# Two-layer attention and gated MLP block with residuals and final norm

A Trainium2 kernel in raw Bass, and a series of changes to it. Each change is traced through the code, then its result is given.

The kernel walks one list of steps, `order`, on the scalar, vector and tensor engines, and each of them acts on the steps that concern it. Weights arrive by half in the three raw slots of `w_raw`; `act` rounds each quarter into `w_hi` with a `round` step (`first_round` for the first two) and `dve` writes the remainder into `w_lo` with a `rest` step (`first_rest` for the first two), over nine slots, so that the tensor engine can multiply high and low parts. Groups of products alternate between two pairs of PSUM banks and are evacuated as values, queries, keys, gates, gelu inputs or residual sums. For the first set of heads `dve` scales each bank into `tanh` before `act` copies it into `q_stack` or `k_twice`. Semaphores that only count, such as `xT_hi`, `hi_ready`, `lo_ready`, `heads_scaled` and `heads_high`, order everything across engines.

## The inputs

The reference program's inputs, by name, type and shape:

~~~text
x: float32 [1, 256, 1024]
norm_g: float32 [2, 1024]
final_norm_g: float32 [1024]
ab_w_in: float32 [1, 1024, 3584]
ab_w_out: float32 [1, 1024, 1024]
gmlp_ln_g: float32 [1, 512]
gmlp_ln_b: float32 [1, 512]
gmlp_w_s: float32 [1, 4, 128, 128]
gmlp_b_s: float32 [1, 4, 128]
c_w_in: float32 [1, 1024, 4096]
c_w_out: float32 [1, 1024, 1024]
~~~

## The kernel

This version passes the check below. Parts that the changes do not touch are left out, as marked.

~~~python
import math
from contextlib import ExitStack
import concourse.bass as bass
from concourse import mybir
from concourse.alu_op_type import AluOpType as ALU
P = 128
SEQ = 256
TILES = SEQ // P
D = 1024
CHUNKS = D // P
BLOCK = 512
HALF_CHUNKS = CHUNKS // 2
HEAD = 64
EVEN_HEADS = 8
ODD_HEADS = 16
HEADS_OF_SET = 8
GROUPS = 4
EPS = 1e-6
SCALE = HEAD ** -0.5
MASKED = -1e30
GELU_C = math.sqrt(2.0 / math.pi)
GELU_A = 0.044715
RAW_SLOTS = 3
SPLIT_SLOTS = 9
SOON, AHEAD, RATE, MOST_TURNS, LAG = 4, 13, 2.0, 5.0, 2
HEADS_AT = (
    ((10, 14, 19, 23),
     (7, 9, 10, 12, 14, 17, 19, 21),
     (3, 3, 6, 9, 10, 12, 13, 17)),
    ((9, 13, 15, 20),
     (5, 7, 9, 10, 13, 14, 15, 18),
     (3, 4, 6, 7, 10, 10, 13, 14)),
    ((8, 11, 14, 21),
     (4, 5, 8, 9, 11, 12, 14, 17),
     (3, 3, 4, 4, 9, 9, 13, 14)),
)
EVEN_AT = (
    (8, ("gelu_inner", 3)), (9, ("gelu_outer", 3)), (10, ("layer_norm", 0)), (13, ("layer_norm", 1)),
    (20, ("mix", 0)), (26, ("mix", 1)), (24, ("gating", 0)), (29, ("y_pair", 0)), (29, ("y_pair", 1)),
    (25, ("gelu_inner", 5)), (27, ("gelu_outer", 5)), (27, ("mix_u", 0)), (30, ("mix_u", 1)),
    (37, ("gating", 1)), (43, ("y_pair", 2)), (44, ("y_pair", 3)),
)
NORM_AT = (
    (-13, ("residual", 0, 0)), (-10, ("residual", 0, 1)), (-6, ("scale", 0)), (-3, ("hidden", 0)),
    (-2, ("residual", 1, 0)), (4, ("residual", 1, 1)), (5, ("scale", 1)), (12, ("hidden", 1)),
)
ODD_AT = (
    (1, ("gating", 2)), (4, ("y_pair", 4)), (7, ("y_pair", 5)), (19, ("gating", 3)), (21, ("y_pair", 6)),
    (22, ("y_pair", 7)),
)
END_AT = (
    (12, ("residual", 2, 0)), (11, ("residual", 2, 1)), (7, ("scale", 2)), (9, ("residual", 3, 0)),
)
ROWS_AT, WINDOWS_AT = (3, -1)
WARM = 9
def plan():
    halves, groups, items = [], [], []
    def whole(matrix, column, kind, place):
        g = len(groups)
        groups.append((kind, place))
        for part in range(2):
            h = len(halves)
            halves.append((matrix, part * HALF_CHUNKS, column))
            items.extend((g, h, q, None) for q in range(2))
    def output(matrix, parts):
        g = len(groups)
        groups.extend([("residual", 0), ("residual", 1)])
        for part in parts:
            h = len(halves)
            halves.extend((matrix, part * HALF_CHUNKS, c * BLOCK) for c in range(2))
            for tile in range(TILES):
                items.extend((g + tile, h + c, q, c) for c in range(2) for q in range(2))
    u, v, ga, q, k, vv, gb = (i * BLOCK for i in range(7))
    whole("even_in", vv, "value", 0)
    whole("even_in", q, "query", 0)
    whole("even_in", k, "key", 0)
    whole("even_in", v, "gelu", 1)
    whole("even_in", gb, "gate", 1)
    whole("even_in", u, "gelu", 0)
    whole("even_in", ga, "gate", 0)
    output("even_out", (1, 0))
    g, h = len(groups), len(halves)
    groups.extend([("value_tile", 0), ("value_tile", 1)])
    halves.extend(("odd_in", part * HALF_CHUNKS, 2 * D + c * BLOCK) for c in range(2) for part in range(2))
    for tile in range(TILES):
        items.extend((g + tile, h + i, q, i // 2) for i in range(4) for q in range(2))
    for c in range(2):
        whole("odd_in", c * BLOCK, "query", c)
        whole("odd_in", D + c * BLOCK, "key", c)
    for c in range(2):
        whole("odd_in", 3 * D + c * BLOCK, "gate", c)
    output("odd_out", (0, 1))
    return halves, groups, items
HALVES, GROUPS_OF_BANKS, ITEMS = plan()
FIRST_ODD = GROUPS_OF_BANKS.index(("value_tile", 0))
LAST_ITEM_OF_GROUP = {item[0]: n for n, item in enumerate(ITEMS)}
LAST_ITEM_OF_QUARTER = {2 * item[1] + item[2]: n for n, item in enumerate(ITEMS)}
VALUE_KINDS = ("value", "value_tile")
SPLIT_KINDS = ("query", "key")
def steps():
# ... lines 101 to 113 left out
    def at(position, *what):
        extra.setdefault(position, []).extend(what)
    def heads(heads_set, start):
        for stage, places in zip(("values", "transpose", "scores"), HEADS_AT[heads_set]):
            for n, place in enumerate(places):
                at(start + place, (stage, heads_set * len(places) + n))
# ... lines 120 to 130 left out
    for place, step in ODD_AT:
        at(2 * first_item[16] + place, step)
    end = 2 * len(ITEMS)
    for place, step in END_AT:
        at(end - place, step)
    first_use = {}
    for n, item in enumerate(ITEMS):
        first_use.setdefault(2 * item[1] + item[2], n)
    freed, turns, rounded = {}, 0.0, []
    for n, item in enumerate(ITEMS):
        if n >= 2:
            turns = min(turns + (RATE if item[3] is None else RATE / 2), MOST_TURNS)
        for half in range(2):
            while half == 0 and n >= 2 and split < 2 * len(HALVES):
                soon = first_use[split] <= n + SOON
                before = split - SPLIT_SLOTS
                if before >= 0 and freed.get(before, n) > n - 1:
                    break
                if not soon and (turns < 1.0 or first_use[split] > n + AHEAD):
                    break
                if split == 6:
                    out.append(("squares", 0))
                out.append(("round", split))
                rounded.append(split)
                split += 1
                turns = max(turns - 1.0, -1.0)
            lag = LAG + {12: 2, 13: 2, 14: 2, 15: 1}.get(n, 0)
            while rounded and (len(rounded) > lag or first_use[rounded[0]] <= n + 1):
                out.append(("rest", rounded.pop(0)))
            out.extend(extra.pop(2 * n + half, ()))
            out.append(("product", n, half))
        if LAST_ITEM_OF_QUARTER[2 * item[1] + item[2]] == n:
            freed[2 * item[1] + item[2]] = n
        g = item[0]
        if LAST_ITEM_OF_GROUP[g] == n and GROUPS_OF_BANKS[g][0] not in ("gelu", "residual"):
            out.append(("evacuate", g))
            if GROUPS_OF_BANKS[g][0] == "value":
                out.append(("rows_copy", 0))
    assert not extra, extra
    out.extend([("residual", 3, 1), ("scale", 3)])
    return out
def count_of_kind(kinds, group):
    return sum(k in kinds for k, _ in GROUPS_OF_BANKS[: group + 1])
def build(nc, x, x_turned, final_norm_g, ab_w_in, ab_w_out, gmlp_ln_g, gmlp_ln_b, gmlp_w_s, gmlp_b_s,
          c_w_in, c_w_out, out):
    fp32 = mybir.dt.float32
    fp32r = mybir.dt.float32r
    int32 = mybir.dt.int32
    ACT = mybir.ActivationFunctionType
    matrices = {"even_in": ab_w_in[0], "even_out": ab_w_out[0], "odd_in": c_w_in[0], "odd_out": c_w_out[0]}
    order = steps()
    x_tiles = x[0].rearrange("(t p) c -> t p c", p=P)
    out_tiles = out[0].rearrange("(t p) c -> t p c", p=P)
    N_HEADS = EVEN_HEADS + ODD_HEADS
    ctx = ExitStack()
    with ctx:
        def sb(name, shape, dtype=fp32):
            return ctx.enter_context(nc.sbuf_tensor(name, shape, dtype))
        def sem(name):
            return ctx.enter_context(nc.semaphore(name))
# ... lines 191 to 238 left out
        rel4 = gate[:, 0, 0, 0:2 * P].bitcast(int32)
        rel16 = gate[:, 0, 0, 2 * P:4 * P].bitcast(int32)
        rel_i = gate[:, 1, 0, 0:2 * P].bitcast(int32)
        n_held = gate[:, 1, 1, 0:2 * P]
        part_a = gate[:, 0, 1, 0:2 * P]
        part_b = gate[:, 0, 1, 2 * P:4 * P]
        in_window = gate[:, 1, 1, 2 * P:4 * P]
        banks = [ctx.enter_context(nc.psum_tensor(f"products{i}", [P, BLOCK], fp32)) for i in range(4)]
        score_banks = [ctx.enter_context(nc.psum_tensor(f"scores{i}", [P, BLOCK], fp32)) for i in range(2)]
        turn_bank = ctx.enter_context(nc.psum_tensor("turned", [P, BLOCK], fp32))
        value_bank = ctx.enter_context(nc.psum_tensor("attended", [P, BLOCK], fp32))
        w_loaded = [sem(f"w_loaded{i}") for i in range(RAW_SLOTS)]
        x_loaded = [sem(f"x_loaded{i}") for i in range(TILES)]
        gains_kept = sem("gains_kept")
        xT_loaded = [sem(f"xT_loaded{i}") for i in range(5)]
        xT_hi, xT_lo = sem("xT_hi"), sem("xT_lo")
        first_hi, first_lo = sem("first_hi"), sem("first_lo")
        first_squares = sem("first_squares")
        rstd_parts = sem("rstd_parts")
        ones_ready = sem("ones_ready")
        rows_turned, rows_ready = sem("rows_turned"), sem("rows_ready")
        heads_scaled = sem("heads_scaled")
        final_gain_loaded = sem("final_gain_loaded")
        ws_loaded, ln_loaded, bias_loaded = sem("ws_loaded"), sem("ln_loaded"), sem("bias_loaded")
        stored = sem("stored")
        hi_ready, lo_ready = sem("hi_ready"), sem("lo_ready")
        products_done = sem("products_done")
        act_emptied, dve_emptied = sem("act_emptied"), sem("dve_emptied")
        heads_high, heads_low = sem("heads_high"), sem("heads_low")
        low_cleared = sem("low_cleared")
        keys_twice = [sem(f"keys_twice{i}") for i in range(2)]
# ... lines 270 to 287 left out
        y_turned, y_hi, y_lo = sem("y_turned"), sem("y_hi"), sem("y_lo")
        def pair(group):
            return banks[2 * (group % 2)], banks[2 * (group % 2) + 1]
        def wait_emptied(engine, group):
            if GROUPS_OF_BANKS[group][0] in VALUE_KINDS:
                engine.wait_ge(act_emptied, count_of_kind(VALUE_KINDS, group))
            elif GROUPS_OF_BANKS[group][0] in SPLIT_KINDS:
                engine.wait_ge(heads_low, 2 * count_of_kind(SPLIT_KINDS, group))
            elif GROUPS_OF_BANKS[group][0] == "residual":
                engine.wait_ge(added, 2 * count_of_kind(("residual",), group))
            else:
                engine.wait_ge(dve_emptied, count_of_kind(("gate", "gelu"), group))
        def dve_emptied_before(group):
            return count_of_kind(("gate", "gelu"), group - 1)
        def tanh_writes_before(group):
            return TILES * dve_emptied_before(group)
        def value_column(head):
            return HEAD * (head if head < EVEN_HEADS else head - EVEN_HEADS)
        def rows_of(side):
            return slice(side * HEAD, (side + 1) * HEAD)
        def split_source(group):
            return (tanh[:, 0, :], tanh[:, 1, :]) if set_of_heads(group) == 0 else pair(group)
        def set_of_heads(group):
            return count_of_kind(SPLIT_KINDS, group - 1) // 2
        def heads_of(bank, side):
            return slice(4 * bank + side, 4 * bank + side + 3, 2)
        def y_place(n):
            first = (4, 6, 0, 2)[n] if n < HALF_CHUNKS else 2 * (n - HALF_CHUNKS)
            return first, (turn_bank if n in (1, 3, 7) else value_bank)
        block = ctx.enter_context(nc.Block())
        @block.sync
        def _(sp):
            for n, (matrix, chunk, column) in enumerate(HALVES):
# ... lines 321 to 330 left out
                if n == 1:
                    sp.dma_start(w_raw[:, 1, 0:2], rows[:, 0:2]).then_inc(w_first[2], 16)
                    sp.dma_start(xT[:, 6:8], rest_of_x[:, 6:8]).then_inc(xT_loaded[4], 16)
                    sp.dma_start(w_raw[:, 1, 2:4], rows[:, 2:4]).then_inc(w_loaded[1], 16)
                    continue
# ... lines 336 to 351 left out
        def _(pool):
# ... lines 353 to 355 left out
            nc.gpsimd.memset(mask_even[:], 0.0).then_inc(const_pool, 1)
            pool.wait_ge(const_pool, 1)
            nc.gpsimd.affine_select(out=ident[:], in_=ident[:], compare_op=ALU.not_equal, fill=1.0,
                                    base=0, pattern=[[-1, P]], channel_multiplier=1)
# ... lines 360 to 363 left out
            nc.gpsimd.memset(in_window, 1.0).then_inc(iota_ready, 1)
            pool.wait_ge(iota_ready, 1)
            nc.gpsimd.affine_select(out=in_window, in_=in_window, compare_op=ALU.is_ge, fill=0.0, base=0,
                                    pattern=[[1, 2 * P]], channel_multiplier=-1).then_inc(iota_ready, 1)
            def root_of_squares(n):
                first, second = sumsq[:, n, 0:1], sumsq[:, n, 1:2]
                nth = n - TILES
                pool.wait_ge(squares, 2 * nth + 1)
                nc.gpsimd.tensor_scalar(first, first, EPS, None, ALU.add).then_inc(with_eps, 1)
                pool.wait_ge(squares, 2 * nth + 2)
                pool.wait_ge(with_eps, 2 * nth + 1)
                nc.gpsimd.tensor_tensor(first, first, second, ALU.add).then_inc(with_eps, 1)
                pool.wait_ge(with_eps, 2 * nth + 2)
                nc.gpsimd.tensor_tensor(rstd[:, n:n + 1], first, power[:], ALU.pow).then_inc(rstd_ready, 1)
            def first_root():
                pool.wait_ge(first_squares, TILES)
                nc.gpsimd.tensor_scalar(mean_square[:], mean_square[:], EPS, None, ALU.add).then_inc(rstd_parts, 1)
                pool.wait_ge(rstd_parts, 1)
                nc.gpsimd.tensor_tensor(rstd[:, 0:TILES], mean_square[:], power[:].to_broadcast([P, TILES]),
                                        ALU.pow).then_inc(rstd_parts, 1)
                pool.wait_ge(rstd_parts, 2)
                nc.gpsimd.tensor_scalar(half_rstd[:], rstd[:, 0:TILES], 0.5, None, ALU.mult).then_inc(rstd_parts, 1)
                nc.gpsimd.tensor_scalar(gelu_rstd[:], rstd[:, 0:TILES], math.sqrt(GELU_C * GELU_A), None, ALU.mult)
                nc.gpsimd.tensor_scalar(ln_eps[:], mean_square[:], 4 * EPS, None, ALU.mult)
                pool.wait_ge(rstd_parts, 3)
                nc.gpsimd.tensor_tensor(quarter_rstd2[:], half_rstd[:], half_rstd[:], ALU.mult).then_inc(rstd_parts, 1)
            pool.wait_ge(xT_loaded[0], 16)
            nc.gpsimd.tensor_copy(gain_of[:], first_gain).then_inc(gains_kept, 1)
            def second_copy(heads_set, i):
                to = k_twice[heads_set]
                pool.wait_ge(heads_high, 4 * heads_set + 2 + i + 1)
                for side in range(2):
                    nc.gpsimd.tensor_copy(to[rows_of(1 - side), heads_of(i, side), :],
                                          to[rows_of(side), heads_of(i, side), :].bitcast(fp32)
                                          ).then_inc(keys_twice[i], 1)
                    pool.wait_ge(keys_twice[i], 2 * heads_set + side + 1)
            first_root()
            nc.gpsimd.memset(k_low[:].bitcast(fp32), 0.0).then_inc(low_cleared, 1)
            pool.wait_ge(ws_loaded, 16)
            nc.gpsimd.affine_select(out=wsT, in_=wsT, compare_op=ALU.is_ge, fill=0.0, base=0,
                                    pattern=[[0, GROUPS], [1, P]], channel_multiplier=-1).then_inc(ws_masked, 1)
            pool.wait_ge(mask_built, 1)
            nc.gpsimd.affine_select(out=mask_odd[:], in_=mask_odd[:], compare_op=ALU.is_ge, fill=MASKED,
                                    base=P, pattern=[[-1, 2 * P]], channel_multiplier=1).then_inc(mask_built, 1)
            for i in range(2):
                pool.wait_ge(mask_built, 2)
                second_copy(0, i)
            for t in range(TILES):
                pool.wait_ge(stats2, t + 1)
                nc.gpsimd.tensor_tensor(meanvar[:, t, 1:2], meanvar[:, t, 1:2], ln_eps[:, t:t + 1],
                                        ALU.add).then_inc(ln_plus, 1)
                pool.wait_ge(ln_plus, 2 * t + 1)
                nc.gpsimd.tensor_tensor(rstd[:, 6 + t:7 + t], meanvar[:, t, 1:2], power[:],
                                        ALU.pow).then_inc(ln_plus, 1)
            root_of_squares(2)
            root_of_squares(3)
            for group in (1, 2):
                for i in range(2):
                    second_copy(group, i)
            pool.wait_ge(gated, 3)
            pool.dma_start(gain, final_norm_g[None, :].partition_broadcast(P)).then_inc(final_gain_loaded, 16)
            root_of_squares(4)
            root_of_squares(5)
        @block.scalar
        def _(act):
            nc.scalar.dma_start(first_x, x_turned[:, 0:2 * CHUNKS + SEQ]).then_inc(xT_loaded[0], 16)
            nc.scalar.dma_start(xT[:, 1:2], rest_of_x[:, 1:2]).then_inc(xT_loaded[1], 16)
            nc.scalar.dma_start(xT[:, 2:4], rest_of_x[:, 2:4]).then_inc(xT_loaded[2], 16)
            nc.scalar.dma_start(xT[:, 4:6], rest_of_x[:, 4:6]).then_inc(xT_loaded[3], 16)
            act.wait_ge(const_pool, 1)
            nc.scalar.activation(rstd[:, 0:1], power[:], ACT.Tanh)
            def square_sum(n, c):
                t = n % TILES
                nc.scalar.activation(tanh[:, t, :], h[:, t, c * BLOCK:(c + 1) * BLOCK], ACT.Square,
                                     scale=D ** -0.5, accum_out=sumsq[:, n, c:c + 1]).then_inc(squares, 1)
            def hidden_high(t):
                act.wait_ge(gains_kept, 1)
                for i, bank in enumerate((score_banks, (turn_bank, value_bank))[t]):
                    act.wait_ge(hidden_turned, 2 * t + i + 1)
                    for c in range(4):
                        gain_col = CHUNKS + 4 * i + c
                        last = nc.scalar.mul(hnT_hi[:, 4 * i + c, t * P:(t + 1) * P], bank[:, c * P:(c + 1) * P],
                                             gain_of[:, gain_col:gain_col + 1])
                    last.then_inc(hidden_hi, 1)
            for step in order:
                what, n = step[0], step[1]
                if what == "turned_x":
                    act.wait_ge(xT_loaded[0], 16)
                    act.wait_ge(xT_loaded[(0, 1, 2, 2, 3, 3, 4, 4)[n]], 16)
                    nc.scalar.mul(hnT_hi[:, n, :], xT[:, n, :] if n else xT_0,
                                  first_gain[:, n:n + 1]).then_inc(xT_hi, 1)
                elif what == "squares":
                    whole = tanh[:].rearrange("p t c -> p (t c)")
                    for t in range(TILES):
                        act.wait_ge(x_loaded[t], 16)
                        if t:
                            act.wait_ge(first_squares, t)
                        nc.scalar.activation(whole, h[:, t, :], ACT.Square, scale=D ** -0.5,
                                             accum_out=mean_square[:, t:t + 1]).then_inc(first_squares, 1)
                elif what == "first_round":
                    act.wait_ge((w_first[0], w_first[1], w_first[3], w_loaded[0])[n], 16)
                    nc.scalar.copy(w_hi[:, n // 2, n % 2, :], w_raw[:, 0, n, :]).then_inc((first_hi, hi_ready)[n % 2], 1)
                elif what == "rows_copy":
                    act.wait_ge(rows_turned, 1)
                    nc.scalar.copy(rstd_rows[:], turn_bank[:, 0:SEQ]).then_inc(rows_ready, 1)
                elif what == "round":
                    half, quarter = n // 2, n % 2
                    if n == 2:
                        act.wait_ge(w_first[2], 16)
                    else:
                        act.wait_ge(w_loaded[half % RAW_SLOTS], 16 * (half // RAW_SLOTS + 1))
                    if n >= SPLIT_SLOTS:
                        act.wait_ge(products_done, LAST_ITEM_OF_QUARTER[n - SPLIT_SLOTS] + 1)
                    part = slice(2 * quarter, 2 * quarter + 2)
                    nc.scalar.copy(w_hi[:, n % SPLIT_SLOTS, :, :],
                                   w_raw[:, half % RAW_SLOTS, part, :]).then_inc(hi_ready, 1)
                elif what == "evacuate":
                    kind, place = GROUPS_OF_BANKS[n]
                    act.wait_ge(products_done, LAST_ITEM_OF_GROUP[n] + 1)
                    if kind in SPLIT_KINDS:
                        to = (q_stack if kind == "query" else k_twice)[set_of_heads(n)]
                        for i, bank in enumerate(split_source(n)):
                            if set_of_heads(n) == 0:
                                act.wait_ge(heads_scaled, 2 * count_of_kind(SPLIT_KINDS, n - 1) + i + 1)
                            for side in range(2):
                                rows = rows_of(side)
                                last = nc.scalar.copy(to[rows, heads_of(i, side), :],
                                                      bank[rows, :].rearrange("p (a b) -> p a b", b=SEQ))
                            last.then_inc(heads_high, 1)
                    elif kind == "value":
                        act.wait_ge(rstd_parts, 2)
                        for t, bank in enumerate(pair(n)):
                            last = nc.scalar.mul(v[:, t, 0:BLOCK], bank[:], rstd[:, t:t + 1])
# ... lines 497 to 501 left out
                    elif kind == "gate":
                        if dve_emptied_before(n):
                            act.wait_ge(dve_emptied, dve_emptied_before(n))
                        for t, bank in enumerate(pair(n)):
                            half = half_rstd[:, t:t + 1] if n < FIRST_ODD else 0.5
                            if t == 0 and n < FIRST_ODD:
                                act.wait_ge(rstd_parts, 4)
                            nc.scalar.activation(tanh[:, t, :], bank[:], ACT.Tanh, scale=half).then_inc(tanh_ready, 1)
                elif what == "gelu_inner":
                    act.wait_ge(products_done, LAST_ITEM_OF_GROUP[n] + 1)
                    if dve_emptied_before(n):
                        act.wait_ge(dve_emptied, dve_emptied_before(n))
                    act.wait_ge(rstd_parts, 4)
                    for t, bank in enumerate(pair(n)):
                        nc.scalar.activation(y[:, t, 0:BLOCK], bank[:], ACT.Square,
                                             scale=gelu_rstd[:, t:t + 1]).then_inc(squared, 1)
                elif what == "gelu_outer":
                    first = TILES * sum(k == "gelu" for k, _ in GROUPS_OF_BANKS[:n])
                    for t in range(TILES):
                        act.wait_ge(inner_ready, first + t + 1)
                        nc.scalar.activation(tanh[:, t, :], y[:, t, 0:BLOCK], ACT.Tanh,
                                             scale=rstd[:, t:t + 1]).then_inc(tanh_ready, 1)
                elif what == "scores":
                    act.wait_ge(masked, n + 1)
                    for t, (a, b) in enumerate(((0, P), (P, 3 * P))):
                        last = nc.scalar.activation(probs[:, n % 2, a:b], probs[:, n % 2, a:b], ACT.Exp,
# ... lines 528 to 530 left out
                elif what == "transpose":
                    act.wait_ge(probs_turned, n + 1)
                    if n >= 2:
                        act.wait_ge(values_done, n // 2)
                    nc.scalar.copy(probsT[:, n % 2, :], turn_bank[:, 0:3 * P]).then_inc(probsT_ready, 1)
                elif what == "y_pair":
                    act.wait_ge(y_turned, n + 1)
                    chunk, bank = y_place(n)
                    nc.scalar.copy(yT_hi[:, chunk:chunk + 2, :],
                                   bank[:].rearrange("p (a b) -> p a b", b=SEQ)).then_inc(y_hi, 1)
                elif what == "residual":
                    act.wait_ge(added, 2 * n + step[2] + 1)
                    if n or step[2]:
                        act.wait_ge(squares, 2 * n + step[2])
                    square_sum(n + 2, step[2])
                elif what == "hidden":
                    hidden_high(n)
                elif what == "scale" and n >= 2:
                    act.wait_ge(rstd_ready, n + 1)
                    act.wait_ge(with_gain, n - 1)
                    cols = hn[:, n % TILES, BLOCK:D]
                    nc.scalar.mul(cols, cols, rstd[:, n + 2:n + 3]).then_inc(final_act, 1)
        @block.vector
        def _(dve):
            def chain(instruction, semaphore, value):
                instruction.then_inc(semaphore, 1)
                dve.wait_ge(semaphore, value)
# ... lines 558 to 570 left out
            def scale_tile(n, times):
# ... lines 572 to 582 left out
                for c in range(times):
                    cols = slice(c * BLOCK, (c + 1) * BLOCK)
                    nc.vector.tensor_scalar(hn[:, t, cols], source[:, t, cols], rstd[:, n:n + 1], None,
                                            ALU.mult).then_inc(scaled, 1)
            def hidden_low(t):
                dve.wait_ge(gains_kept, 1)
                for i, bank in enumerate((score_banks, (turn_bank, value_bank))[t]):
                    dve.wait_ge(hidden_hi, 2 * t + i + 1)
                    for c in range(4):
                        gain_col = CHUNKS + 4 * i + c
                        place = (slice(None), 4 * i + c, slice(t * P, (t + 1) * P))
                        last = nc.vector.scalar_tensor_tensor(
                            out=hnT_lo[place], in0=bank[:, c * P:(c + 1) * P], scalar=gain_of[:, gain_col:gain_col + 1],
                            in1=hnT_hi[place].bitcast(fp32), op0=ALU.mult, op1=ALU.subtract)
                    last.then_inc(hidden_ready, 1)
            for step in order:
                what, n = step[0], step[1]
                if what == "rest":
                    half, quarter = n // 2, n % 2
                    dve.wait_ge(hi_ready, n + 1)
                    part = slice(2 * quarter, 2 * quarter + 2)
                    nc.vector.tensor_tensor(w_lo[:, n % SPLIT_SLOTS, :, :], w_raw[:, half % RAW_SLOTS, part, :],
                                            w_hi[:, n % SPLIT_SLOTS, :, :].bitcast(fp32),
                                            ALU.subtract).then_inc(lo_ready, 1)
                elif what == "first_rest":
                    dve.wait_ge((first_hi, hi_ready)[n % 2], n // 2 + 1)
                    nc.vector.tensor_tensor(w_lo[:, n // 2, n % 2, :], w_raw[:, 0, n, :],
                                            w_hi[:, n // 2, n % 2, :].bitcast(fp32),
                                            ALU.subtract).then_inc((first_lo, lo_ready)[n % 2], 1)
                elif what == "turned_x":
                    dve.wait_ge(xT_hi, n + 1)
                    nc.vector.scalar_tensor_tensor(
                        out=hnT_lo[:, n, :], in0=xT[:, n, :] if n else xT_0, scalar=first_gain[:, n:n + 1],
                        in1=hnT_hi[:, n, :].bitcast(fp32), op0=ALU.mult, op1=ALU.subtract).then_inc(xT_lo, 1)
                elif what == "evacuate" and GROUPS_OF_BANKS[n][0] in SPLIT_KINDS:
                    heads_set = set_of_heads(n)
                    banks_before = 2 * count_of_kind(SPLIT_KINDS, n - 1)
                    if heads_set == 0:
                        dve.wait_ge(products_done, LAST_ITEM_OF_GROUP[n] + 1)
                        dve.wait_ge(rows_ready, 1)
                        if banks_before:
                            dve.wait_ge(heads_high, banks_before)
                            dve.wait_ge(heads_low, banks_before)
                        for i, bank in enumerate(pair(n)):
                            nc.vector.tensor_tensor(
                                tanh[:, i, :].rearrange("p (a b) -> p a b", b=SEQ),
                                bank[:].rearrange("p (a b) -> p a b", b=SEQ),
                                rstd_rows[:].unsqueeze(1).to_broadcast([P, 2, SEQ]), ALU.mult).then_inc(heads_scaled, 1)
                    if GROUPS_OF_BANKS[n][0] == "key":
                        dve.wait_ge(low_cleared, 1)
                        if heads_set:
                            dve.wait_ge(scores_done, HEADS_OF_SET * heads_set)
                    for i, bank in enumerate(split_source(n)):
                        dve.wait_ge(heads_high, banks_before + i + 1)
                        for side in range(2):
                            rows, those = rows_of(side), heads_of(i, side)
                            if GROUPS_OF_BANKS[n][0] == "query":
                                high = q_stack[heads_set][rows, those, :]
                                to = q_stack[heads_set][rows_of(1 - side), those, :]
                            else:
                                high = k_twice[heads_set][rows, those, :]
                                to = k_low[rows, those, :]
                            last = nc.vector.tensor_tensor(to, bank[rows, :].rearrange("p (a b) -> p a b", b=SEQ),
                                                           high.bitcast(fp32), ALU.subtract)
                        last.then_inc(heads_low, 1)
                elif what == "evacuate" and GROUPS_OF_BANKS[n][0] == "gate":
                    for t, bank in enumerate(pair(n)):
# ... lines 650 to 671 left out
                elif what == "layer_norm":
# ... lines 673 to 678 left out
                    nc.vector.scalar_tensor_tensor(out=vt, in0=vt, scalar=meanvar[:, n, 0:1], in1=ln_g,
                                                   op0=ALU.subtract, op1=ALU.mult).then_inc(centred, 1)
                    dve.wait_ge(centred, n + 1)
                    dve.wait_ge(ln_plus, 2 * n + 2)
                    nc.vector.scalar_tensor_tensor(out=vt, in0=vt, scalar=rstd[:, 6 + n:7 + n], in1=ln_b,
                                                   op0=ALU.mult, op1=ALU.add).then_inc(v_normed, 1)
                elif what == "mix_u":
                    dve.wait_ge(mix_done, n + 1)
# ... lines 687 to 728 left out
                elif what == "values":
# ... lines 730 to 733 left out
                    nc.vector.tensor_tensor(
                        y[:, :, column:column + 2 * HEAD].rearrange("p t (a d) -> p a t d", a=2),
                        value_bank[:, 0:4 * HEAD].rearrange("p (a t d) -> p a t d", a=2, t=TILES),
                        rden[:, pair_of, :].unsqueeze(3).to_broadcast([P, 2, TILES, HEAD]),
                        ALU.mult).then_inc(attended, 1)
                elif what == "y_pair":
                    chunk, bank = y_place(n)
# ... lines 741 to 743 left out
                elif what == "residual":
                    layer, t, c = n // TILES, n % TILES, step[2]
                    group = (7, 17)[layer] + t
                    dve.wait_ge(products_done, LAST_ITEM_OF_GROUP[group] + 1 - 2 * (1 - c))
                    cols = slice(c * BLOCK, (c + 1) * BLOCK)
                    nc.vector.tensor_tensor(h[:, t, cols], h[:, t, cols], pair(group)[c][:],
# ... lines 750 to 758 left out
        def _(pe):
            def turn(to, of):
                return nc.tensor.matmul(to, of, ident[:], is_transpose=True, start=True, stop=True)
            def hidden_turn(t):
                for i, bank in enumerate((score_banks, (turn_bank, value_bank))[t]):
                    pe.wait_ge(scaled, 2 * t + i + 1)
                    for c in range(4):
                        last = turn(bank[:, c * P:(c + 1) * P], hn[:, t, (4 * i + c) * P:(4 * i + c + 1) * P])
                    last.then_inc(hidden_turned, 1)
# ... lines 768 to 772 left out
            for step in order:
                what, n = step[0], step[1]
                if what == "product":
# ... lines 776 to 808 left out
                    else:
# ... lines 810 to 813 left out
                        if kind == "value":
# ... lines 815 to 817 left out
                            else:
                                pe.wait_ge(hi_ready, n + 1)
                            pe.wait_ge(xT_lo, chunk + 1)
                            for x_part in (hi, lo):
                                for t, to in targets:
# ... lines 823 to 922 left out
_NAMES = ("x", "x_turned", "final_norm_g", "ab_w_in", "ab_w_out", "gmlp_ln_g", "gmlp_ln_b", "gmlp_w_s",
          "gmlp_b_s", "c_w_in", "c_w_out")
def kernel(**inputs):
# ... lines 926 to 935 left out
    for name in _NAMES:
        a = np.ascontiguousarray(laid[name])
        arrays[f"in_{name}"] = a
        args.append(nc.dram_tensor(f"in_{name}", a.shape, mybir.dt.from_np(a.dtype), kind="ExternalInput").ap())
    out = nc.dram_tensor("out_0", (1, SEQ, D), mybir.dt.float32, kind="ExternalOutput").ap()
# ... lines 941 to 944 left out
~~~

## The check

Each version is built for the chip and then run in the instruction-level simulator with its race detector on. The run must end, and the outputs must be finite and agree with the reference within bounds. A version can fail by a data race (a PSUM bank conflict among them), a semaphore race, a deadlock, NaN or inf, wrong values, a read of memory that it has not written, or a refusal by the build. The simulator fills memory that was never written with NaN and refuses most reads of bytes that still belong to an earlier tile.

## Change 1, to the kernel above

~~~diff
--- before.py
+++ after.py
@@ -52,7 +52,7 @@
     (12, ("residual", 2, 0)), (11, ("residual", 2, 1)), (7, ("scale", 2)), (9, ("residual", 3, 0)),
 )
 ROWS_AT, WINDOWS_AT = (3, -1)
-WARM = 9
+WARM = 8
 def plan():
     halves, groups, items = [], [], []
     def whole(matrix, column, kind, place):
@@ -251,7 +251,7 @@
         x_loaded = [sem(f"x_loaded{i}") for i in range(TILES)]
         gains_kept = sem("gains_kept")
         xT_loaded = [sem(f"xT_loaded{i}") for i in range(5)]
-        xT_hi, xT_lo = sem("xT_hi"), sem("xT_lo")
+        xT_first, xT_hi, xT_lo = sem("xT_first"), sem("xT_hi"), sem("xT_lo")
         first_hi, first_lo = sem("first_hi"), sem("first_lo")
         first_squares = sem("first_squares")
         rstd_parts = sem("rstd_parts")
@@ -448,10 +448,11 @@
             for step in order:
                 what, n = step[0], step[1]
                 if what == "turned_x":
+                    if n < 2:
+                        continue
                     act.wait_ge(xT_loaded[0], 16)
-                    act.wait_ge(xT_loaded[(0, 1, 2, 2, 3, 3, 4, 4)[n]], 16)
-                    nc.scalar.mul(hnT_hi[:, n, :], xT[:, n, :] if n else xT_0,
-                                  first_gain[:, n:n + 1]).then_inc(xT_hi, 1)
+                    act.wait_ge(xT_loaded[(2, 2, 3, 3, 4, 4)[n - 2]], 16)
+                    nc.scalar.mul(hnT_hi[:, n, :], xT[:, n, :], first_gain[:, n:n + 1]).then_inc(xT_hi, 1)
                 elif what == "squares":
                     whole = tanh[:].rearrange("p t c -> p (t c)")
                     for t in range(TILES):
@@ -610,7 +611,14 @@
                                             w_hi[:, n // 2, n % 2, :].bitcast(fp32),
                                             ALU.subtract).then_inc((first_lo, lo_ready)[n % 2], 1)
                 elif what == "turned_x":
-                    dve.wait_ge(xT_hi, n + 1)
+                    if n < 2:
+                        dve.wait_ge(xT_loaded[0], 16)
+                        dve.wait_ge(xT_loaded[n], 16)
+                        nc.vector.tensor_scalar(hnT_hi[:, n, :], xT[:, n, :] if n else xT_0, first_gain[:, n:n + 1],
+                                                None, ALU.mult).then_inc(xT_first, 1)
+                        dve.wait_ge(xT_first, n + 1)
+                    else:
+                        dve.wait_ge(xT_hi, n - 1)
                     nc.vector.scalar_tensor_tensor(
                         out=hnT_lo[:, n, :], in0=xT[:, n, :] if n else xT_0, scalar=first_gain[:, n:n + 1],
                         in1=hnT_hi[:, n, :].bitcast(fp32), op0=ALU.mult, op1=ALU.subtract).then_inc(xT_lo, 1)
~~~

The change moves the high product of the first two `x` chunks from `act` to `dve` under a new semaphore `xT_first`, renumbers `xT_hi` for the rest, and lowers `WARM` by one. Two things are to be checked: whether every wait on `xT_hi` matches its new count, and whether `dve` writes `hnT_hi` chunks 0 and 1 only from loaded data and before anything reads them.

`act` leaves `turned_x` by `continue` for `n < 2`, so it raises `xT_hi` for chunks 2 to 7 only: to 1 after chunk 2 and to 6 after chunk 7. `dve` waits with `dve.wait_ge(xT_hi, n - 1)`, which is 1 for chunk 2 and 6 for chunk 7. `dve` itself raises `xT_first`, not `xT_hi`. A count of n - 1 therefore means that chunks 2 to n are written, and the highest wait can be met.

For chunks 0 and 1 `dve` first awaits `xT_loaded[0]`, the transfer into `first_x`, and `xT_loaded[n]`, which for chunk 1 is the transfer of `xT[:, 1:2]`. Its `tensor_scalar` raises `xT_first` to 1 and then 2, and `dve.wait_ge(xT_first, n + 1)` stands before the subtraction. That wait is needed: the Trainium skill's page "VectorE: DVE Perf Modes" says that program order does not make a read after write on this engine safe. The subtraction raises `xT_lo`, and the value products start behind `pe.wait_ge(xT_lo, chunk + 1)`. Both places hold.

Verdict: it passes the check.

Result: the version passed the check.

## Change 2, on top of change 1

~~~diff
--- before.py
+++ after.py
@@ -163,6 +163,13 @@
             freed[2 * item[1] + item[2]] = n
         g = item[0]
         if LAST_ITEM_OF_GROUP[g] == n and GROUPS_OF_BANKS[g][0] not in ("gelu", "residual"):
+            if g in (1, 2):
+                out.append(("scale_heads", g))
+                if g == 1:
+                    out += [("round", split), ("rest", split)]
+                    split += 1
+                else:
+                    out.append(("rest", rounded.pop(0)))
             out.append(("evacuate", g))
             if GROUPS_OF_BANKS[g][0] == "value":
                 out.append(("rows_copy", 0))
~~~

The change adds a `scale_heads` step and an early `rest`, for group 1 together with its `round`, before the evacuation of groups 1 and 2 in `steps`. Two things are to be checked: whether each head bank is scaled into `tanh` exactly once before `act` copies it, and whether `lo_ready` still rises in quarter order, so that a count reached means that quarter of `w_lo` is written.

`act` compares `what` with `"scale"` by equality, and `dve` still scales inside its `evacuate` branch under `heads_set == 0`. Groups 1 and 2 each raise `heads_scaled` twice, to 1, 2 and to 3, 4, which are the counts that `act` awaits. Each bank is scaled once before its copy, so the first place holds.

`RATE` pays two rounds an item: 10 and 11 at item 5, 12 and 13 at item 6, 14 and 15 at item 7. Quarter 16 stops there, since quarter 16 - 9 = 7 is not yet in `freed`. With a lag of 2, rests through 13 are out and `rounded` holds 14 and 15. After item 7 the new lines append `("round", split), ("rest", split)` with `split` 16, so the rests run 13, 16, 14, 15.

`lo_ready` is 14 after rest 13, 15 after rest 16 and 16 after rest 14. Sixteen should stand for halves 0 to 7, yet `dve` still has quarter 15 to read. Half 7 lies in raw slot 7 % 3 = 1, which half 10 reloads. `lo_ready` is the only semaphore that a `rest` raises, so count 16 releases that load, and it overwrites `w_raw` unordered with rest 15: a data race.

Verdict: it fails with a data race.

Result: the version failed with a data race.

~~~text
RaceCondition: Single-core race (core 0)
WRITE(w_raw) without proper synchronization with prior op READ(w_raw) which is DVE instruction #46, but this WRITE is only synchronized with DVE instructions through #45. The current op is SDMA packets on HWDGE queue of SP (qSPDynamicHW) engines 0,1,2,3,4,5,6,7,8,9,10,11,12,13,14,15 (#21 on engine 0).
Prior Instruction I-884 : DVE TensorTensor wait:S[hi_ready]>=16 out=[dt.float32r@w_lo_set+6144:[[9216, 128], [1, 1024]]] in=[dt.float32@w_raw_set+3072:[[6144, 128], [1, 1024]], dt.float32@w_hi_set+6144:[[9216, 128], [1, 1024]]] op=AluOpType.subtract  update:S[lo_ready]++1
[cut]
~~~

## Change 3, to the kernel above

~~~diff
--- before.py
+++ after.py
@@ -23,6 +23,9 @@
 RAW_SLOTS = 3
 SPLIT_SLOTS = 9
 SOON, AHEAD, RATE, MOST_TURNS, LAG = 4, 13, 2.0, 5.0, 2
+LAST_ROUND = {2: 6, 3: 7, 4: 9, 5: 9, 6: 9, 7: 9, 8: 11, 9: 13, 10: 14, 11: 15, 12: 15, 13: 17, 14: 18, 15: 19, 16: 20,
+              17: 21, 18: 22, 19: 23, 20: 25, 21: 26, 22: 28, 23: 30}
+LAGS = {4: 0, 5: 0, 6: 0, 7: 0, 8: 1, 9: 1, 10: 1, 11: 1, 12: 4, 13: 4, 14: 1, 15: 1}
 HEADS_AT = (
     ((10, 14, 19, 23),
      (7, 9, 10, 12, 14, 17, 19, 21),
@@ -72,8 +75,8 @@
                 items.extend((g + tile, h + c, q, c) for c in range(2) for q in range(2))
     u, v, ga, q, k, vv, gb = (i * BLOCK for i in range(7))
     whole("even_in", vv, "value", 0)
+    whole("even_in", k, "key", 0)
     whole("even_in", q, "query", 0)
-    whole("even_in", k, "key", 0)
     whole("even_in", v, "gelu", 1)
     whole("even_in", gb, "gate", 1)
     whole("even_in", u, "gelu", 0)
@@ -143,6 +146,8 @@
         for half in range(2):
             while half == 0 and n >= 2 and split < 2 * len(HALVES):
                 soon = first_use[split] <= n + SOON
+                if split > LAST_ROUND.get(n, split):
+                    break
                 before = split - SPLIT_SLOTS
                 if before >= 0 and freed.get(before, n) > n - 1:
                     break
@@ -154,7 +159,7 @@
                 rounded.append(split)
                 split += 1
                 turns = max(turns - 1.0, -1.0)
-            lag = LAG + {12: 2, 13: 2, 14: 2, 15: 1}.get(n, 0)
+            lag = LAGS.get(n, LAG)
             while rounded and (len(rounded) > lag or first_use[rounded[0]] <= n + 1):
                 out.append(("rest", rounded.pop(0)))
             out.extend(extra.pop(2 * n + half, ()))
@@ -163,6 +168,13 @@
             freed[2 * item[1] + item[2]] = n
         g = item[0]
         if LAST_ITEM_OF_GROUP[g] == n and GROUPS_OF_BANKS[g][0] not in ("gelu", "residual"):
+            if g in (1, 2):
+                out.append(("scale_heads", g))
+                if g == 1:
+                    out += [("round", split), ("rest", split)]
+                    split += 1
+                else:
+                    out.append(("rest", rounded.pop(0)))
             out.append(("evacuate", g))
             if GROUPS_OF_BANKS[g][0] == "value":
                 out.append(("rows_copy", 0))
@@ -614,20 +626,21 @@
                     nc.vector.scalar_tensor_tensor(
                         out=hnT_lo[:, n, :], in0=xT[:, n, :] if n else xT_0, scalar=first_gain[:, n:n + 1],
                         in1=hnT_hi[:, n, :].bitcast(fp32), op0=ALU.mult, op1=ALU.subtract).then_inc(xT_lo, 1)
+                elif what == "scale_heads":
+                    banks_before = 2 * count_of_kind(SPLIT_KINDS, n - 1)
+                    dve.wait_ge(products_done, LAST_ITEM_OF_GROUP[n] + 1)
+                    dve.wait_ge(rows_ready, 1)
+                    if banks_before:
+                        dve.wait_ge(heads_high, banks_before)
+                        dve.wait_ge(heads_low, banks_before)
+                    for i, bank in enumerate(pair(n)):
+                        nc.vector.tensor_tensor(
+                            tanh[:, i, :].rearrange("p (a b) -> p a b", b=SEQ),
+                            bank[:].rearrange("p (a b) -> p a b", b=SEQ),
+                            rstd_rows[:].unsqueeze(1).to_broadcast([P, 2, SEQ]), ALU.mult).then_inc(heads_scaled, 1)
                 elif what == "evacuate" and GROUPS_OF_BANKS[n][0] in SPLIT_KINDS:
                     heads_set = set_of_heads(n)
                     banks_before = 2 * count_of_kind(SPLIT_KINDS, n - 1)
-                    if heads_set == 0:
-                        dve.wait_ge(products_done, LAST_ITEM_OF_GROUP[n] + 1)
-                        dve.wait_ge(rows_ready, 1)
-                        if banks_before:
-                            dve.wait_ge(heads_high, banks_before)
-                            dve.wait_ge(heads_low, banks_before)
-                        for i, bank in enumerate(pair(n)):
-                            nc.vector.tensor_tensor(
-                                tanh[:, i, :].rearrange("p (a b) -> p a b", b=SEQ),
-                                bank[:].rearrange("p (a b) -> p a b", b=SEQ),
-                                rstd_rows[:].unsqueeze(1).to_broadcast([P, 2, SEQ]), ALU.mult).then_inc(heads_scaled, 1)
                     if GROUPS_OF_BANKS[n][0] == "key":
                         dve.wait_ge(low_cleared, 1)
                         if heads_set:
~~~

The change puts the first key group before the query group, paces rounds by `LAST_ROUND` and `LAGS`, and moves the head scaling into a `scale_heads` step. Two things are to be checked: whether the rests added around groups 1 and 2 keep `lo_ready` in quarter order, and whether the `heads_high` count in `second_copy` still covers the key rows it copies.

`LAST_ROUND` holds rounds at quarter 9 for items 4 to 7, and `LAGS` is 0 there, so item 4 issues rests 6 to 9 and `rounded` is empty when group 1 ends at item 7. The added `round` and `rest` take quarter 10, straight after rest 9. Rounds 11 to 15 follow at items 8 to 11 with a lag of 1: rests 11 and 12 at item 9, 13 at item 10, 14 at item 11. When group 2 ends, `rounded` holds only 15, and `rounded.pop(0)` issues it next. Quarter order is kept.

The key is now group 1, so its two banks raise `heads_high` to 1 and 2 and the query's raise it to 3 and 4. `second_copy(0, i)` awaits 3 + i, which includes both key banks. Sets 1 and 2 keep query first, so key banks give 7, 8 and 11, 12, the counts awaited.

`scale_heads` carries the same waits and two increments per group, and the old block is gone. `act` awaits 1, 2 for the key and 3, 4 for the query. Before the query overwrites `tanh`, `dve` awaits `heads_high` 2 and `heads_low` 2.

Verdict: it passes the check.

Result: the version passed the check.

## Change 4, on top of change 1

~~~diff
--- before.py
+++ after.py
@@ -615,10 +615,8 @@
                         dve.wait_ge(xT_loaded[0], 16)
                         dve.wait_ge(xT_loaded[n], 16)
                         nc.vector.tensor_scalar(hnT_hi[:, n, :], xT[:, n, :] if n else xT_0, first_gain[:, n:n + 1],
-                                                None, ALU.mult).then_inc(xT_first, 1)
-                        dve.wait_ge(xT_first, n + 1)
-                    else:
-                        dve.wait_ge(xT_hi, n - 1)
+                                                None, ALU.mult).then_inc(xT_hi, 1)
+                    dve.wait_ge(xT_hi, n + 1)
                     nc.vector.scalar_tensor_tensor(
                         out=hnT_lo[:, n, :], in0=xT[:, n, :] if n else xT_0, scalar=first_gain[:, n:n + 1],
                         in1=hnT_hi[:, n, :].bitcast(fp32), op0=ALU.mult, op1=ALU.subtract).then_inc(xT_lo, 1)
~~~

The change drops `xT_first`'s increments and waits, so that `dve` counts its two chunks on `xT_hi` beside `act` and waits there for `n + 1`. Two things are to be checked: whether the wait for chunks 0 and 1 can be met only by `dve`'s own write of `hnT_hi`, and whether the count for a later chunk implies `act`'s write of that chunk.

`dve`'s `tensor_scalar` now raises `xT_hi` for chunks 0 and 1, while `act`'s `nc.scalar.mul` raises the same semaphore for chunks 2 to 7. `act` awaits only `xT_loaded[0]` and the transfer of its own chunk, `xT_loaded[2]` for chunks 2 and 3. No line puts its increments behind anything `dve` does with `xT_hi`.

`dve` awaits 1 for chunk 0 and 2 for chunk 1. Once `xT_loaded[2]` is complete, `act` can supply both counts from chunks 2 and 3 while `dve`'s own write of `hnT_hi[:, 0, :]` is unfinished. The subtraction then reads that chunk with nothing ordering it behind the write; the Trainium skill's page "VectorE: DVE Perf Modes" reports stale data for such a pair, so a chip is exposed too.

For a later chunk the sum is n + 1, and `dve` gives at most 2 of it, so at least n - 1 come from `act`, which covers chunks 2 to n. That place holds. The early waits do not: either of two unordered increments of `xT_hi` can meet them, which is a semaphore race.

Verdict: it fails with a semaphore race.

Result: the version failed with a semaphore race.

~~~text
SemaphoreRace: Activation (I-265) increments semaphore 112:xT_hi from 2 to 3 and is not ordered after DVE (I-801)'s wait for it >= 1, which can be met by DVE (I-799) (incremented it to 1) and also by this update: on hardware the wait may pass after either.
~~~

## Change 5, to the kernel above

~~~diff
--- before.py
+++ after.py
@@ -23,6 +23,9 @@
 RAW_SLOTS = 3
 SPLIT_SLOTS = 9
 SOON, AHEAD, RATE, MOST_TURNS, LAG = 4, 13, 2.0, 5.0, 2
+LAST_ROUND = {2: 6, 3: 7, 4: 9, 5: 9, 6: 9, 7: 9, 8: 11, 9: 13, 10: 14, 11: 15, 12: 15, 13: 17, 14: 18, 15: 19, 16: 20,
+              17: 21, 18: 22, 19: 23, 20: 25, 21: 26, 22: 28, 23: 30}
+LAGS = {4: 0, 5: 0, 6: 0, 7: 0, 8: 1, 9: 1, 10: 1, 11: 1, 12: 4, 13: 4, 14: 1, 15: 1}
 HEADS_AT = (
     ((10, 14, 19, 23),
      (7, 9, 10, 12, 14, 17, 19, 21),
@@ -72,8 +75,8 @@
                 items.extend((g + tile, h + c, q, c) for c in range(2) for q in range(2))
     u, v, ga, q, k, vv, gb = (i * BLOCK for i in range(7))
     whole("even_in", vv, "value", 0)
+    whole("even_in", k, "key", 0)
     whole("even_in", q, "query", 0)
-    whole("even_in", k, "key", 0)
     whole("even_in", v, "gelu", 1)
     whole("even_in", gb, "gate", 1)
     whole("even_in", u, "gelu", 0)
@@ -154,7 +157,7 @@
                 rounded.append(split)
                 split += 1
                 turns = max(turns - 1.0, -1.0)
-            lag = LAG + {12: 2, 13: 2, 14: 2, 15: 1}.get(n, 0)
+            lag = LAGS.get(n, LAG)
             while rounded and (len(rounded) > lag or first_use[rounded[0]] <= n + 1):
                 out.append(("rest", rounded.pop(0)))
             out.extend(extra.pop(2 * n + half, ()))
@@ -391,7 +394,7 @@
             nc.gpsimd.tensor_copy(gain_of[:], first_gain).then_inc(gains_kept, 1)
             def second_copy(heads_set, i):
                 to = k_twice[heads_set]
-                pool.wait_ge(heads_high, 4 * heads_set + 2 + i + 1)
+                pool.wait_ge(heads_high, 4 * heads_set + (2 if heads_set else 0) + i + 1)
                 for side in range(2):
                     nc.gpsimd.tensor_copy(to[rows_of(1 - side), heads_of(i, side), :],
                                           to[rows_of(side), heads_of(i, side), :].bitcast(fp32)
~~~

The change puts the first key group before the query group, takes the rest lag from `LAGS`, defines `LAST_ROUND`, and lowers the `heads_high` count that `second_copy` awaits for set 0. Two things are to be checked: whether that count means the key rows of `k_twice` are written, and whether each rest comes in time for its product and the reload of `w_raw`.

`whole("even_in", k, "key", 0)` now makes the key group 1 and the query group 2. `act` raises `heads_high` once per bank, on the copy of the second side, so the key's banks give 1 and 2. `second_copy(0, i)` awaits 0 + 0 + i + 1, which is 1 and 2. For sets 1 and 2 the query still comes first, and 4 * `heads_set` + 2 + i + 1 gives 7, 8 and 11, 12, the key banks there. The count means the rows are written.

`LAST_ROUND` has no reader. Rests leave `rounded` only by `pop(0)`, so `lo_ready` counts in quarter order, and `first_use[rounded[0]] <= n + 1` forces a rest out before its product whatever the lag. At items 4 to 7 the lag is 0, and rests through 15 are out. The largest lag in `LAGS`, 4, is at items 12 and 13: 19, 20 and 21 stay until item 14. Round 22, issued there first, needs half 11 in raw slot 2, held by half 8; its rests, 16 and 17, came at items 9 and 10. Round 24 needs half 12, which replaces half 9, whose rest 19 comes at item 14, two items earlier.

Verdict: it passes the check.

Result: the version passed the check.
